# A change to a kernel

A Trainium2 kernel in Tile. Each change is traced through the code before it is run; then its result is given, and at the end why.

## The inputs

From the reference program:

~~~python
D_MODEL = 1024
BATCH = 1
SEQ = 1024
DEPTH = 1
GDN_HEADS = 8
GDN_HEAD_DIM = 128
GDN_WIDTH = GDN_HEADS * GDN_HEAD_DIM
CONV_K = 5
GLA_HEADS = 4
GLA_KEY_DIM = D_MODEL // 2
GLA_VAL_DIM = D_MODEL
GLA_HEAD_K = GLA_KEY_DIM // GLA_HEADS
GLA_HEAD_V = GLA_VAL_DIM // GLA_HEADS
GLA_GATE_RANK = 16
GLA_GATE_NORMALIZER = 16.0
CHUNK = 64
NORM_EPS = 1e-6
IN_SIZES = [
    3 * GDN_WIDTH,
    GDN_WIDTH,
    GDN_HEADS,
    GDN_HEADS,
    GDN_HEADS,
    GDN_HEADS,
    GLA_KEY_DIM,
    GLA_KEY_DIM,
    GLA_VAL_DIM,
    GLA_VAL_DIM,
    GLA_GATE_RANK,
    GLA_GATE_RANK,
    D_MODEL,
    D_MODEL,
]
N_IN = int(sum(IN_SIZES))
IN_SPLITS = [int(s) for s in np.cumsum(IN_SIZES)[:-1]]
kernel_name = "bidir_gdn_gla_gated_hybrid"
_drawn_inputs = setup_inputs
def setup_inputs(seed: int = 0) -> dict:
    key = jax.random.key(seed)
    ks = jax.random.split(key, 20)
    L, D = DEPTH, D_MODEL
    def nrm(k, shape, scale):
        return jax.random.normal(k, shape, jnp.float32) * scale
    def dt_bias(k):
        u = jax.random.uniform(k, (L, GDN_HEADS), jnp.float32)
        dt = jnp.exp(u * (math.log(0.1) - math.log(0.001)) + math.log(0.001))
        return dt + jnp.log(-jnp.expm1(-dt))
    def a_log(k):
        return jnp.log(jax.random.uniform(k, (L, GDN_HEADS), jnp.float32, 1.0, 16.0))
    return {
        "x": nrm(ks[0], (BATCH, SEQ, D), 1.0),
        "ln_pre_w": 1.0 + nrm(ks[1], (L, D), 0.02),
        "w_in": nrm(ks[2], (L, D, N_IN), D ** -0.5),
        "conv_w": nrm(ks[3], (L, CONV_K, 3 * GDN_WIDTH), CONV_K ** -0.5),
        "a_log_fwd": a_log(ks[4]),
        "a_log_bwd": a_log(ks[5]),
        "dt_bias_fwd": dt_bias(ks[6]),
        "dt_bias_bwd": dt_bias(ks[7]),
        "gdn_norm_w": 1.0 + nrm(ks[8], (L, GDN_HEAD_DIM), 0.02),
        "w_proj_gdn": nrm(ks[9], (L, GDN_WIDTH, D), GDN_WIDTH ** -0.5),
        "gk_w2_fwd": nrm(ks[10], (L, GLA_GATE_RANK, GLA_KEY_DIM), GLA_GATE_RANK ** -0.5),
        "gk_b2_fwd": nrm(ks[11], (L, GLA_KEY_DIM), 0.01),
        "gk_w2_bwd": nrm(ks[12], (L, GLA_GATE_RANK, GLA_KEY_DIM), GLA_GATE_RANK ** -0.5),
        "gk_b2_bwd": nrm(ks[13], (L, GLA_KEY_DIM), 0.01),
        "gla_norm_w": 1.0 + nrm(ks[14], (L, GLA_HEAD_V), 0.02),
        "w_proj_gla": nrm(ks[15], (L, GLA_VAL_DIM, D), GLA_VAL_DIM ** -0.5),
        "w_out": nrm(ks[16], (L, D, D), D ** -0.5),
        "ln_post_w": 1.0 + nrm(ks[17], (L, D), 0.02),
    }
def setup_inputs(seed=0):
    import zlib
    import numpy as np
    out = dict(_drawn_inputs(seed))
    spreads = {}
    factors = {'gdn_norm_w': 21.851,
     'gk_b2_fwd': 25.664,
     'gk_b2_bwd': 26.59,
     'gla_norm_w': 23.866,
     'ln_post_w': 12.016}
    for name, (base, spread) in spreads.items():
        noise = np.random.default_rng([zlib.crc32(name.encode()), seed]).standard_normal(out[name].shape)
        drawn = base * np.exp(spread * noise) if base else spread * noise
        out[name] = __import__('jax').numpy.asarray(drawn.astype(out[name].dtype))
    for name, factor in factors.items():
        out[name] = (out[name] * factor).astype(out[name].dtype)
    return out
~~~

## The kernel

This version passes the check below. Parts that the changes do not touch are left out, as marked.

~~~python
from contextlib import ExitStack, contextmanager
import concourse.bass as bass
import concourse.tile as tile
from concourse import mybir
from concourse._compat import with_exitstack
from concourse.act_sets import SETS
F32 = mybir.dt.float32
F32R = mybir.dt.float32r
AF = mybir.ActivationFunctionType
ALU = mybir.AluOpType
P = 128
T = 1024
D = 1024
NT = T // P
KD = D // P
KH = KD // 2
HA = 8
HB = 4
EPS = 1e-6
C_Z = 3072
C_AB = 4096
C_QB = 4128
C_KB = 4640
C_VB = 5152
C_GB = 6176
C_R = 7200
C_GA = 7232
C_GBT = 8256
WRAW, WSPLIT, XS, XP = 2, 4, 4, 3
A_ORDER = (1, 0, 2)
X_POOL = (1, 3, 5, 7)
LO_POOL = "azqv"
GA_AHEAD, GA_HEAD = 2, 2
GDN_FILL = [0, 0, 0, 0, 0, 0, 0, 13]
GLA_FILL = [1, 1, 1]
EXP_LN = [t.name for t in SETS].index("natural_log_exp_and_others")
SILU = [t.name for t in SETS].index("silu_and_others")
SQRT = [t.name for t in SETS].index("sqrt_and_others")
P_HEAD = 100000
P_Z = 115000
P_Y = 10000
P_DT = 12000
P_FILL = 10000000
CONSTS = {}
def const_array():
    import numpy as np
    k = np.arange(P)[:, None]
    i = np.arange(P)[None, :]
    f = lambda m: m.astype(np.float32)
    parts = {}
    parts["ident"] = f(k == i)
    parts["iu"] = f(k <= i)
    parts["il"] = f(k >= i)
    parts["su"] = f(k > i)
    parts["sl"] = f(k < i)
    cf = np.where(i >= 64, f((k >= 64) & (k <= i)), -f((k > i) & (k <= 63)))
    cb = np.where(i < 64, f((k >= i) & (k <= 63)), -f((k >= 64) & (k < i)))
    lo, hi = f(k <= 63), f(k >= 64)
    parts["cf"] = np.concatenate([cf, lo[:, :1], hi[:, :1]], 1) / 16.0
    parts["cb"] = np.concatenate([cb, hi[:, :1], lo[:, :1]], 1) / 16.0
    p = np.arange(P)
    half = (p % 32) // 16
    r = np.arange(32)[None, :, None]
    s = np.arange(16)[None, None, :]
    parts["yinit"] = f(r == 2 * s + half[:, None, None]).reshape(P, 512)
    off = 0
    for n, a in parts.items():
        CONSTS[n] = (off, a.shape[1])
        off += a.shape[1]
    return np.ascontiguousarray(np.concatenate(list(parts.values()), 1), dtype=np.float32)
@with_exitstack
def layer_kernel(
    ctx: ExitStack,
    tc: tile.TileContext,
    x, ln_pre_w, w_in, conv_w, a_log_fwd, a_log_bwd, dt_bias_fwd, dt_bias_bwd,
    gdn_norm_w, w_proj_gdn, gk_w2_fwd, gk_b2_fwd, gk_w2_bwd, gk_b2_bwd,
    gla_norm_w, w_proj_gla, w_out, ln_post_w, consts, out,
):
    nc = tc.nc
    x, out, w_in = x[0], out[0], w_in[0]
    w_proj_gdn, w_proj_gla, w_out = w_proj_gdn[0], w_proj_gla[0], w_out[0]
    conv_w = conv_w[0]
    PS = bass.MemoryType.PSUM
    const = ctx.enter_context(tc.tile_pool(name="const", bufs=1))
    small = ctx.enter_context(tc.tile_pool(name="small", bufs=2))
    wpool = ctx.enter_context(tc.tile_pool(name="wpool", bufs=2))
    gpool = ctx.enter_context(tc.tile_pool(name="gpool", bufs=2))
    hpool = ctx.enter_context(tc.tile_pool(name="hpool", bufs=1))
    dram = ctx.enter_context(tc.tile_pool(name="dram", bufs=1, space=bass.MemoryType.DRAM))
    pj = ctx.enter_context(tc.tile_pool(name="pj", bufs=2, space=PS))
    pg = ctx.enter_context(tc.tile_pool(name="pg", bufs=2, space=PS))
    psc = ctx.enter_context(tc.tile_pool(name="psc", bufs=1, space=PS))
    pacc = ctx.enter_context(tc.tile_pool(name="pacc", bufs=1, space=PS))
    @contextmanager
    def at(priority):
        before = tc.cur_priority
        tc.cur_priority = priority
        yield
        tc.cur_priority = before
    def bank(pool, tag, name):
        return pool.tile([P, 512], F32, tag=tag, name=name)
    def pool_mul(o, a, b):
        nc.vector.tensor_tensor(o, a, b, op=ALU.mult)
    def pool_add(o, a, b):
        nc.vector.tensor_tensor(o, a, b, op=ALU.add)
    def half(t):
        return slice(t * 512, t * 512 + 512)
    def by128(t):
        return t.rearrange("p (n i) -> p n i", i=P)
    def mm3(ps, lh, ll, rh, rl, n):
        steps = [(a, b, k) for k in range(n) for a, b in ((lh, rh), (lh, rl), (ll, rh))]
        for s, (a, b, k) in enumerate(steps):
            nc.tensor.matmul(ps, lhsT=a(k), rhs=b(k), start=(s == 0), stop=(s == len(steps) - 1))
    gdn_w = const.tile([P, 1], F32, name="gdn_w")
    gla_w = const.tile([P, 2], F32, name="gla_w")
    eps_t = {}
    for n, e in (("e6", EPS), ("eq", EPS * EPS * P), ("one", 1.0)):
        eps_t[n] = const.tile([P, 1], F32, name=f"eps_{n}")
        nc.gpsimd.memset(eps_t[n], e)
    hh = [hpool.tile([P, KD, 512], F32R, name=f"hh{i}") for i in range(2)]
    hl = [hpool.tile([P, KD, 512], F32R, name=f"hl{i}") for i in range(2)]
    oa_d, ob_d = (dram.tile([P, KD, T], F32, name=f"o{n}_d") for n in "ab")
    eg_d = dram.tile([2, HA, T], F32, name="eg_d")
    cr_d = dram.tile([HA, 2, T], F32, name="cr_d")
    z_d = dram.tile([P, HA, T], F32, name="z_d")
    r_d = dram.tile([32, T], F32, name="r_d")
    r3_d = dram.tile([2, 3, 17, T], F32, name="r3_d")
    w3_d = dram.tile([2, 3, 17, HB, 2, P], F32, name="w3_d")
    gt_d = [dram.tile([P, KD, T], F32, name=f"gt_d{i}") for i in range(2)]
    def split(src, hi, lo):
        nc.scalar.copy(hi, src)
        nc.vector.tensor_tensor(lo, src, hi.bitcast(F32), op=ALU.subtract)
    def load_w(src, cols, name, g):
        n = sum(w for _, w, _ in cols)
        kn = 512 // n
        raw = wpool.tile([P, kn, n], F32, tag="wraw", name=f"raw_{name}_{g}", bufs=WRAW)
        v = src.rearrange("(k p) n -> p k n", p=P)[:, g * kn:(g + 1) * kn]
        for c, w, to in cols:
            nc.sync.dma_start(raw[:, :, to:to + w], v[:, :, c:c + w])
        hi = wpool.tile([P, kn, n], F32R, tag="whi", name=f"hi_{name}_{g}", bufs=WSPLIT)
        lo = wpool.tile([P, kn, n], F32R, tag="wlo", name=f"lo_{name}_{g}", bufs=WSPLIT)
        i = nc.scalar.copy(hi, raw)
        if name == "sm":
            tc.keep_in_program_order(i)
        if name[0] in LO_POOL:
            nc.gpsimd.tensor_tensor(lo, raw, hi.bitcast(F32), op=ALU.subtract)
        else:
# ... lines 148 to 153 left out
    def plan_gates(place, n):
        gate_at[place] = [left.pop(0) for _ in range(min(n, len(left)))]
        plan.extend(gate_of(i) for i in gate_at[place])
# ... lines 157 to 175 left out
    def load_ahead():
        while len(loaded) < min(used[0] + WSPLIT, len(halves)):
            n_, src_, cols_, g_ = halves[len(loaded)]
            loaded.append(load_w(src_, cols_, n_, g_))
    def next_w(name, g):
        u = used[0]
        assert halves[u][0] == name and halves[u][3] == g, (halves[u], name)
        load_ahead()
        used[0] += 1
        return loaded[u]
# ... lines 186 to 200 left out
    def piece(ps, hi, lo, src, th, g, kn, cols=slice(0, 512)):
        for k in range(kn):
            kk = g * kn + k
            for a, b in ((hi, src[0]), (hi, src[1]), (lo, src[0])):
                nc.tensor.matmul(ps[:, cols], lhsT=a[:, k, :], rhs=b[th][:, kk, cols],
                                 start=kk == 0 and a is hi and b is src[0],
                                 stop=kk == KD - 1 and a is lo)
    def project(name, evac, src=None):
        ps = [bank(pj, "pj", f"pj_{name}_{th}") for th in range(2)]
        for g in range(2):
            hi, lo = next_w(name, g)
            for th in range(2):
                piece(ps[th], hi, lo, src or (hh, hl), th, g, KH)
        for th in range(2):
            evac(th, ps[th])
    def in_steps(name, ps, gn):
        w = [next_w(name, g) for g in range(gn)]
        def step(th, cols):
            for g in range(gn):
                piece(ps[th], *w[g], (hh, hl), th, g, KD // gn, cols)
        return [lambda th=th, c=c: step(th, slice(c, c + 256)) for th in range(2) for c in (0, 256)]
    def project_out(name, dst):
        def evac(th, ps):
            for c in range(2):
                g_ = gpool.tile([P, 256], F32, tag="gt", name=f"g{name}_{th}_{c}")
                nc.scalar.copy(g_, ps[:, 256 * c:256 * c + 256])
                nc.sync.dma_start(dst[:, half(th)][:, 256 * c:256 * c + 256], g_)
        project(name, evac)
    def gates(place):
        for i in gate_at[place]:
            project_out(f"t{i}", gt_d[i // KD][:, i % KD])
    mconst_cm = tc.tile_pool(name="mconst", bufs=1)
    mconst = mconst_cm.__enter__()
    o_y, _ = CONSTS["yinit"]
    o_c, _ = CONSTS["cf"]
    call = mconst.tile([P, CONSTS["su"][0]], F32, name="call")
    cw = mconst.tile([P, 24, 5], F32, name="cw")
    def cst(n):
        o, w = CONSTS[n]
        return call[:, o:o + w]
    ident = cst("ident")
    mask = (cst("iu"), cst("il"))
    oi, _ = CONSTS["iu"]
    mask2 = call[:, oi:oi + 256].rearrange("p (d i) -> p d i", d=2)
    def table(n):
        tc.keep_in_program_order(nc.scalar.add_instruction(mybir.InstLoadActFuncSet(
            name=nc.get_next_instruction_name(), engine=mybir.EngineType.Activation, ins=[], outs=[],
            act_func_set_id=n)))
    def exp_ln_table():
        table(EXP_LN)
    table(SQRT)
    with tc.tile_pool(name="xpool", bufs=2) as xpool:
        xt = [xpool.tile([P, D], F32, tag="xt", name=f"xt{t}", bufs=NT) for t in range(NT)]
        wpre = xpool.tile([P, D], F32, tag="wpre", name="wpre", bufs=1)
        cwn = xpool.tile([5, 3 * D], F32, name="cwn", tag="cwn", bufs=1)
        for t in range(4):
            nc.sync.dma_start(xt[t], x[t * P:(t + 1) * P, :])
            if t == 0:
                nc.sync.dma_start(wpre, ln_pre_w.broadcast_to([P, D]))
                nc.sync.dma_start(call, consts[:, :CONSTS["su"][0]])
        r_x = {}
        def stats(t):
            sq = xpool.tile([P, D], F32, tag="xq", name=f"sq{t}")
            ss, r = (xpool.tile([P, 1], F32, tag=n, name=f"{n}{t}", bufs=NT) for n in ("ssx", "rx"))
            i = nc.scalar.activation(sq, xt[t], AF.Square, accum_out=ss)
            if t < 4:
                tc.keep_in_program_order(i)
            tc.keep_in_program_order(nc.scalar.activation(r, ss, AF.Sqrt, bias=eps_t["e6"][:, 0:1], scale=1.0 / D))
            nc.vector.reciprocal(r, r)
            r_x[t] = r
        pts = {}
        def scaled(t):
            xs = xpool.tile([P, D], F32, tag="xs", name=f"xs{t}", bufs=XS)
            if t in X_POOL:
                nc.gpsimd.tensor_tensor(xs, xt[t], wpre, op=ALU.mult)
                nc.vector.tensor_scalar(xs, xs, r_x[t], None, op0=ALU.mult)
            else:
                nc.vector.scalar_tensor_tensor(xs, xt[t], r_x[t], wpre, op0=ALU.mult, op1=ALU.mult)
            pts[t] = [bank(*((psc, f"s{g}") if t % 2 else (pg, "g")), f"pt{t}_{g}") for g in range(2)]
            for g in range(2):
                for j in range(4):
                    k = 4 * g + j
                    nc.tensor.transpose(pts[t][g][:, j * P:(j + 1) * P], xs[:, k * P:(k + 1) * P], ident)
        def halves_of(t):
            for g in range(2):
                sl = (slice(None), slice(4 * g, 4 * g + 4), slice((t % 4) * P, (t % 4 + 1) * P))
                split(by128(pts[t][g]), hh[t // 4][sl], hl[t // 4][sl])
        for t in range(4):
            stats(t)
        load_ahead()
        for t in range(4):
            scaled(t)
            if t > 0:
                halves_of(t - 1)
        for t in range(4, NT):
            nc.sync.dma_start(xt[t], x[t * P:(t + 1) * P, :])
        nc.sync.dma_start(cwn, conv_w)
        nc.sync.dma_start(gdn_w, gdn_norm_w.rearrange("a p -> p a"))
        nc.sync.dma_start(gla_w, gla_norm_w.rearrange("a (e p) -> p (a e)", p=P))
        halves_of(3)
        for t in range(4, NT):
            stats(t)
            scaled(t)
            if t > 4:
                halves_of(t - 1)
        halves_of(NT - 1)
        ps_sm = [pacc.tile([64, 512], F32, tag=f"o{th}", name=f"pj_sm_{th}") for th in range(2)]
        ps_a = [bank(pj, "pj", f"pj_first_{th}") for th in range(2)]
        sm_steps = in_steps("sm", ps_sm, 1)
        a_steps = in_steps(f"a{A_ORDER[0]}_0", ps_a, 2)
        for i in range(4):
            sm_steps[i]()
            if i < 2:
                a_steps[i]()
        pcw = bank(pg, "g", "pcw")
        for t in range(24):
            nc.tensor.transpose(pcw[:, 5 * t:5 * t + 5], cwn[:, t * P:(t + 1) * P], ident[:5, :5])
        nc.vector.tensor_copy(cw, pcw[:, :120].rearrange("p (t k) -> p t k", k=5))
    SC = [P, 2, HA, NT]
    be = mconst.tile(SC, F32, name="be")
    nb = mconst.tile(SC, F32, name="nb")
    ev = mconst.tile([P, 2, 3, HA, NT], F32, name="ev")
    nE = mconst.tile(SC, F32, name="nE")
    def scan_gates(pool):
        ta_, tb_, tc_ = (pool.tile([P, 512], F32, tag="t2", name=f"scr{i}", bufs=4) for i in range(3))
        part = lambda t, o, n: t[:, o * P:(o + n) * P]
        v4 = lambda t: t.rearrange("p (d h n) -> p d h n", h=HA, n=NT)
        alog = tc_[:, 0:2 * HA].rearrange("p (d h) -> p d h", h=HA)
        dtb = tc_[:, 2 * HA:4 * HA].rearrange("p (d h) -> p d h", h=HA)
        for d, (al, dt) in enumerate(((a_log_fwd, dt_bias_fwd), (a_log_bwd, dt_bias_bwd))):
            nc.scalar.dma_start(alog[:, d, :], al.broadcast_to([P, HA]))
            nc.scalar.dma_start(dtb[:, d, :], dt.broadcast_to([P, HA]))
        smT = pool.tile([64, T], F32, tag="osq", name="smT", bufs=1)
        stl = pool.tile([P, 2, P], F32, tag="stl", name="stl", bufs=1)
        nc.scalar.dma_start(stl, consts[:, CONSTS["su"][0]:CONSTS["su"][0] + 2 * P].rearrange("p (d i) -> p d i", d=2))
        mid = pool.tile([P, 2, 130], F32, tag="t2", name="mid", bufs=4)
        nc.scalar.dma_start(mid, consts[:, o_c:o_c + 260].rearrange("p (d i) -> p d i", d=2))
        strict = [stl[:, d] for d in range(2)]
        ones = part(tb_, 3, 1)
        nc.gpsimd.memset(ones, 1.0)
        for th in range(2):
            nc.vector.tensor_copy(smT[:, half(th)], ps_sm[th])
        nc.sync.dma_start(r_d, smT[0:32])
        pab = bank(pg, "g", "pab")
        for n in range(NT):
            nc.tensor.transpose(pab[:, n * 32:(n + 1) * 32], smT[32:64, n * P:(n + 1) * P], ident[32:64, 32:64])
        ab = v4(part(ta_, 0, 2))
        nc.vector.tensor_copy(ab, pab[:, :256].rearrange("p (n q h) -> p q h n", q=4, h=HA))
        fl = lambda t: t.rearrange("p d h n -> p (d h n)")
        exp_ln_table()
        av = v4(part(tb_, 0, 1))
        nc.vector.tensor_tensor(av, ab[:, 0:2], dtb.unsqueeze(3).broadcast_to(SC), op=ALU.add)
        sp = v4(part(tb_, 1, 1))
        lb = v4(part(tc_, 1, 1))
        for o, v in ((sp, av), (lb, ab[:, 2:4])):
            nc.scalar.activation(o, v, AF.Abs)
            nc.scalar.activation(o, o, AF.Exp, scale=-1.0)
            nc.scalar.activation(o, o, AF.Ln, bias=eps_t["one"][:, 0:1])
        nc.vector.scalar_tensor_tensor(fl(sp), fl(av), 0.0, fl(sp), op0=ALU.max, op1=ALU.add)
        nc.vector.scalar_tensor_tensor(fl(lb), fl(ab[:, 2:4]), 0.0, fl(lb), op0=ALU.min, op1=ALU.subtract)
        nc.scalar.activation(be, lb, AF.Exp)
        nc.scalar.activation(alog, alog, AF.Exp)
        lg = v4(part(tb_, 2, 1))
        nc.vector.tensor_tensor(lg, sp, alog.unsqueeze(3).broadcast_to(SC), op=ALU.mult)
        nc.vector.tensor_scalar(lg, lg, -1.0, None, op0=ALU.mult)
        psg = bank(pg, "g", "psg")
        for d in range(2):
            rhs = lg[:, d].rearrange("p h n -> p (h n)")
            for q, m in enumerate((mask[d], strict[d], ones)):
                o = (d * 3 + q) * 64
                nc.tensor.matmul(psg[:, o:o + 64], lhsT=m, rhs=rhs, start=True, stop=True)
            o = 384 + d * 64
            nc.tensor.matmul(psg[:, o:o + 64], lhsT=mid[:, d, :P], rhs=rhs, start=True, stop=True)
        nc.scalar.activation(ev, psg[:, :384].rearrange("p (d q h n) -> p d q h n", d=2, q=3, h=HA), AF.Exp)
        nc.vector.tensor_scalar(nE, ev[:, :, 0], -1.0, None, op0=ALU.mult)
        cm = part(ta_, 0, 1)
        nc.vector.tensor_scalar(cm, psg[:, 384:512], 16.0, None, op0=ALU.mult)
        nc.vector.tensor_tensor(fl(nb), fl(lb), cm, op=ALU.subtract)
        peg = bank(pg, "g", "peg")
        for d in range(2):
            nc.tensor.transpose(peg[:64, d * P:(d + 1) * P], ev[:, d, 0].rearrange("p h n -> p (h n)"), ident)
            nc.tensor.transpose(peg[:64, (2 + d) * P:(3 + d) * P], cm[:, d * 64:d * 64 + 64], ident)
        eg = pool.tile([64, 4, P], F32, tag="t2", name="eg", bufs=4)
        nc.vector.tensor_copy(eg.rearrange("p d i -> p (d i)"), peg[:64])
        for d in range(2):
            nc.sync.dma_start(eg_d[d].rearrange("h (n i) -> (h n) i", i=P), eg[:, d])
            for h in range(HA):
                nc.sync.dma_start(cr_d[h, d].rearrange("(n i) -> n i", i=P), eg[h * NT:(h + 1) * NT, 2 + d])
    def finish(o_ps, wcol, rs, zs, o, dst, kc):
        pool_mul(zs, rs, zs)
        for sl, ps in o_ps:
            nc.vector.scalar_tensor_tensor(o[:, sl], ps, wcol, zs[:, sl], op0=ALU.mult, op1=ALU.mult)
        nc.sync.dma_start(dst[:, kc], o)
    def rs_of(sq, pair, lhsT, eps, name, banks):
        for i, b in enumerate(banks):
            pm = bank(*b, f"pm_{name}_{i}")
            if pair is None:
                nc.tensor.matmul(pm, lhsT=lhsT, rhs=sq[:, half(i)], start=True, stop=True)
            else:
                split(sq[:, half(i)], *pair)
                nc.tensor.matmul(pm, lhsT=lhsT, rhs=pair[0], start=True, stop=False)
                nc.tensor.matmul(pm, lhsT=lhsT, rhs=pair[1], start=False, stop=True)
            nc.scalar.activation(sq[:, half(i)], pm, AF.Ln, bias=eps_t[eps][:, 0:1])
        return nc.scalar.activation(sq, sq, AF.Exp, scale=-0.5)
    U = 2 * NT
    FW, BW = slice(0, NT), slice(NT, U)
    B32 = lambda b: slice(32 * b, 32 * b + 32)
    H64 = (slice(0, 64), slice(64, 128))
    def gdn_project(h, pool):
        a = [pool.tile([P, T], F32, tag=f"a{j}", name=f"{'qkv'[j]}{h}", bufs=2) for j in range(3)]
        silu = lambda t: tc.keep_in_program_order(nc.scalar.activation(t, t, AF.Silu))
        for j in A_ORDER:
            xp = pool.tile([P, T + 4], F32, tag="xp", name=f"xp{j}_{h}", bufs=XP)
            nc.gpsimd.memset(xp[:, 0:2], 0.0)
            nc.gpsimd.memset(xp[:, T + 2:T + 4], 0.0)
            evac = lambda th, ps: nc.scalar.copy(xp[:, 2 + th * 512:2 + th * 512 + 512], ps)
            if h == 0 and j == A_ORDER[0]:
                evac(0, ps_a[0])
                for i in range(2, 4):
                    a_steps[i]()
                evac(1, ps_a[1])
            else:
                project(f"a{j}_{h}", evac)
            ct = j * 8 + h
            if j == 0:
                nc.scalar.mul(a[j], xp[:, 0:T], cw[:, ct, 0:1])
            else:
                nc.vector.tensor_scalar(a[j], xp[:, 0:T], cw[:, ct, 0:1], None, op0=ALU.mult)
            for k in range(1, 5):
                nc.vector.scalar_tensor_tensor(a[j], xp[:, k:k + T], cw[:, ct, k:k + 1], a[j], op0=ALU.mult, op1=ALU.add)
            if h == 0 and j == A_ORDER[0]:
                table(SILU)
                silu(a[j])
                exp_ln_table()
        if h == 0:
            table(SILU)
            for j in A_ORDER[1:]:
                silu(a[j])
            exp_ln_table()
            with at(P_FILL):
                project_out("z0", z_d[:, 0])
            return a
        project_out(f"z{h}", z_d[:, h])
        zs[h - 1] = gdn_z(h - 1, pool)
        table(SILU)
        for t in a + [zs[h - 1]]:
            silu(t)
        exp_ln_table()
        return a
    zs = {}
    def gla_stacks(pool):
        t2 = lambda n, dt=F32: pool.tile([64, 512], dt, tag="t2", name=n, bufs=4)
        w2 = t2("w2")
        nc.gpsimd.memset(w2, 0.0)
        zero = t2("zero")
        nc.gpsimd.memset(zero, 0.0)
        for d, (w, b) in enumerate(((gk_w2_fwd, gk_b2_fwd), (gk_w2_bwd, gk_b2_bwd))):
            nc.sync.dma_start(w2[32 * d:32 * d + 16, :], w[0])
            nc.sync.dma_start(w2[32 * d + 16:32 * d + 17, :], b)
        wh, wl = t2("w2h", F32R), t2("w2l", F32R)
        split(w2, wh, wl)
        heads = lambda t: t.rearrange("r (h c) -> r h c", h=HB)
        for d in range(2):
            rows = slice(32 * d, 32 * d + 17)
            for i, w in enumerate((wh, wh, wl)):
                nc.sync.dma_start(w3_d[d, i, :, :, d], heads(w[rows].bitcast(F32)))
                nc.sync.dma_start(w3_d[d, i, :, :, 1 - d], heads(zero[0:17]))
        for th in range(2):
            r = t2(f"r{th}")
            nc.gpsimd.memset(r, 1.0)
            for d in range(2):
                nc.sync.dma_start(r[32 * d:32 * d + 16], r_d[16 * d:16 * d + 16, half(th)])
            rh, rl = t2(f"r{th}h", F32R), t2(f"r{th}l", F32R)
            split(r, rh, rl)
            for d in range(2):
                for i, a in enumerate((rh, rl, rh)):
                    nc.sync.dma_start(r3_d[d, i, :, half(th)], a[32 * d:32 * d + 17].bitcast(F32))
    def gdn_z(h, pool):
        z = pool.tile([P, T], F32, tag="zs", name=f"zs{h}", bufs=1)
        nc.sync.dma_start(z, z_d[:, h])
        return z
    def gdn_decay(h, pool):
        dt = pool.tile([P, U, P], F32, tag="dt", name=f"dt{h}", bufs=2)
        nc.sync.dma_start(dt.rearrange("p u i -> p (u i)"),
                          cr_d[h:h + 1].rearrange("h d t -> h (d t)").broadcast_to([P, 2 * T]))
        for d in range(2):
            s = 1 - 2 * d
            us = slice(d * NT, (d + 1) * NT)
            nc.gpsimd.affine_select(dt[:, us], dt[:, us], pattern=[[0, NT], [s, P]], compare_op=ALU.is_ge,
                                    fill=-1e30, base=0, channel_multiplier=-s)
        return dt
    def gdn_inverse(h, pool, sm, qkv, dt):
        qT, kT, vT = qkv
        t2 = lambda n, shape: pool.tile(shape, F32, tag="t2", name=f"{n}{h}", bufs=4)
        ktok = pool.tile([P, T], F32, tag="ktok", name=f"ktok{h}", bufs=2)
        vtok = vT
        n2 = sm.tile([P, NT], F32, tag="n2", name=f"n2_{h}")
        for g in range(2):
            pk = bank(pg, "g", f"pk{h}_{g}")
            for j in range(4):
                n = 4 * g + j
                nc.tensor.transpose(pk[:, j * P:(j + 1) * P], kT[:, n * P:(n + 1) * P], ident)
            nc.scalar.copy(ktok[:, half(g)], pk)
            for j in range(4):
                n = 4 * g + j
                sq = pk[:, j * P:(j + 1) * P]
                nc.scalar.activation(sq, sq, AF.Square, accum_out=n2[:, n:n + 1])
        rk2 = sm.tile([P, NT], F32, tag="rk2", name=f"rk2_{h}")
        nk = sm.tile([P, NT], F32, tag="nk", name=f"nk_{h}")
        nc.vector.tensor_scalar(n2, n2, EPS, None, op0=ALU.add)
        nc.vector.reciprocal(rk2, n2)
        c1 = sm.tile([P, 2, NT], F32, tag="c1", name=f"c1_{h}")
        c2 = sm.tile([P, 2, NT], F32, tag="c2", name=f"c2_{h}")
        tc.keep_in_program_order(nc.scalar.activation(nk, n2, AF.Ln))
        bias = sm.tile([P, 2, NT], F32, tag="bias", name=f"bias_{h}")
        nc.vector.tensor_tensor(bias, nb[:, :, h], nk.unsqueeze(1).broadcast_to([P, 2, NT]), op=ALU.subtract)
        nc.vector.tensor_tensor(c1, be[:, :, h], rk2.unsqueeze(1).broadcast_to([P, 2, NT]), op=ALU.mult)
        nc.vector.tensor_tensor(c2, c1, ev[:, :, 1, h], op=ALU.mult)
        for g in range(2):
            for d in range(2):
                for n in range(4 * g, 4 * g + 4):
                    u = d * NT + n
                    nc.scalar.activation(dt[:, u], dt[:, u], AF.Exp, bias=bias[:, d, n:n + 1])
        um = pool.tile([P, U, P], F32, tag="um", name=f"um{h}", bufs=2)
        for g in range(2):
            pk = bank(pg, "g", f"pgr{h}_{g}")
            for j in range(4):
                ns = slice((4 * g + j) * P, (4 * g + j + 1) * P)
                nc.tensor.matmul(pk[:, j * P:(j + 1) * P], lhsT=kT[:, ns], rhs=kT[:, ns], start=True, stop=True)
            for d in range(2):
                us = slice(d * NT + 4 * g, d * NT + 4 * g + 4)
                nc.vector.tensor_tensor(um[:, us], by128(pk), dt[:, us], op=ALU.mult)
        ul = t2("ul", [P, 32, U])
        uc = t2("uc", [P, NT, 32])
        for b in range(4):
            nc.scalar.copy(ul[B32(b), :, FW], um[B32(b), FW, B32(b)].rearrange("p u i -> p i u"))
            nc.vector.transpose(uc[B32(b)], um[B32(b), BW, B32(b)])
        nc.vector.tensor_copy(ul[:, :, BW], uc.rearrange("p u i -> p i u"))
        ul2 = pool.tile([P, 32, 32], F32, tag="ul2", name=f"ulb{h}", bufs=1)
        nc.vector.transpose(ul2, ul.unsqueeze(2).broadcast_to([P, 32, 2, U]))
        yl = t2("yl", [P, 32, 16])
        nc.gpsimd.dma_start(yl.rearrange("p r s -> p (r s)"), consts[:, o_y:o_y + 512])
        for i in range(31, 0, -1):
            for par in range(2):
# ... lines 545 to 548 left out
                tmp = sm.tile([P, 31 * 8], F32, tag=f"tmp{par}", name=f"tmp{h}_{i}_{par}", bufs=1)
# ... lines 550 to 553 left out
                nc.vector.tensor_tensor(yv[:, 0:i], yv[:, 0:i], tv, op=ALU.subtract)
        yt = t2("yt", [P, 16, 32])
        nc.vector.tensor_copy(yt, yl.rearrange("p r s -> p s r"))
        yt2 = t2("ytb", [P, 16, 2, 16])
        nc.vector.transpose(yt2.rearrange("p s h u -> p (s h u)"), yt.rearrange("p s r -> p (s r)"))
        yq = t2("yq", [P, U, 32])
        nc.vector.tensor_copy(yq.rearrange("p u (s h) -> p s h u", h=2), yt2)
        xq = t2("xq", [P, U, 32])
        nc.vector.transpose(xq.rearrange("p u i -> p (u i)"), yq.rearrange("p u i -> p (u i)"))
        ysrc = lambda d: yq if d == 0 else xq
        xsrc = lambda d: xq if d == 0 else yq
        us_of = (FW, BW)
        for d in range(2):
            for b in range(4):
                nc.scalar.copy(um[B32(b), us_of[d], B32(b)], ysrc(d)[B32(b), us_of[d], :])
        xa = t2("xa", [P, NT, 64])
        nc.gpsimd.memset(xa, 0.0)
        nc.vector.tensor_copy(xa[B32(0), :, 0:32], xq[B32(0), FW, :])
# ... lines 572 to 576 left out
        for d in range(2):
            for a, e in pairs[d]:
                for n in range(NT):
                    u = d * NT + n
                    nc.tensor.matmul(p1[B32(e), n * 32:n * 32 + 32], lhsT=um[B32(a), u, B32(e)],
                                     rhs=xsrc(d)[B32(a), u, :], start=True, stop=True)
        p1s = t2("p1s", [P, NT, 32])
        nc.vector.tensor_scalar(p1s.rearrange("p n i -> p (n i)"), p1[:, :256], -1.0, None, op0=ALU.mult)
        py = bank(pg, "g", f"py_{h}")
        for d in range(2):
            for a, e in pairs[d]:
                for n in range(NT):
                    u = d * NT + n
                    nc.tensor.matmul(py[B32(a), n * 32:n * 32 + 32], lhsT=p1s[B32(e), n, :],
                                     rhs=um[B32(e), u, B32(e)], start=True, stop=True)
        px = bank(pg, "g", f"px_{h}")
        for d, e in ((0, 1), (1, 2)):
            for n in range(NT):
                u = d * NT + n
                nc.tensor.matmul(px[B32(e), n * 32:n * 32 + 32], lhsT=um[B32(e), u, B32(e)],
                                 rhs=p1s[B32(e), n, :], start=True, stop=True)
        v32 = lambda ps: ps[:, :256].rearrange("p (n i) -> p n i", i=32)
        for d in range(2):
# ... lines 600 to 604 left out
        for d in range(2):
            a, e = H64[d], H64[1 - d]
            for n in range(NT):
                nc.tensor.matmul(p2[e, n * 64:n * 64 + 64], lhsT=um[a, d * NT + n, e], rhs=xa[a, n, :],
                                 start=True, stop=True)
        p2s = t2("p2s", [P, NT, 64])
        nc.scalar.mul(p2s.rearrange("p n i -> p (n i)"), p2, -1.0)
        p3 = bank(pg, "g", f"p3_{h}")
        for d in range(2):
            a, e = H64[d], H64[1 - d]
            for n in range(NT):
                nc.tensor.matmul(p3[a, n * 64:n * 64 + 64], lhsT=p2s[e, n, :], rhs=um[e, d * NT + n, e],
                                 start=True, stop=True)
        for d in range(2):
            a, e = H64[d], H64[1 - d]
# ... lines 620 to 628 left out
        for g in range(2):
            pk = bank(pg, "g", f"pkq{h}_{g}")
            for j in range(4):
                ns = slice((4 * g + j) * P, (4 * g + j + 1) * P)
                nc.tensor.matmul(pk[:, j * P:(j + 1) * P], lhsT=kT[:, ns], rhs=qT[:, ns], start=True, stop=True)
            for d in range(2):
                us = slice(d * NT + 4 * g, d * NT + 4 * g + 4)
                nc.vector.tensor_tensor(dt[:, us], by128(pk), dt[:, us], op=ALU.mult)
        return dt, um, ktok, vtok, c2
    def gdn_scan(h, pool, sm, qkv, dt, um, ktok, vtok, c2):
        qT, kT, _ = qkv
        qes = []
        for d in range(2):
            qe = pool.tile([P, T], F32, tag="qe", name=f"qe{d}_{h}", bufs=2)
# ... lines 643 to 645 left out
        osq = pool.tile([P, T], F32, tag="osq", name=f"osq{h}", bufs=1)
        nc.scalar.activation(osq, qT, AF.Square, scale=P * EPS ** 0.5)
        po = [bank(pacc, f"o{g}", f"po{h}_{g}") for g in range(2)]
        po_n = lambda n: po[n // 4][:, (n % 4) * P:(n % 4 + 1) * P]
        S = [None, None]
# ... lines 651 to 655 left out
        def add_o(n, lhsT, rhs):
            b = n // 4
            count[b] += 1
            nc.tensor.matmul(po_n(n), lhsT=lhsT, rhs=rhs, start=count[b] == 1, stop=count[b] == len(todo[b]))
        for s in range(NT):
# ... lines 661 to 663 left out
            for d, n in un:
# ... lines 665 to 667 left out
                else:
                    nc.tensor.matmul(pc[d][:, 0:P], lhsT=kT[:, ns], rhs=S[d], start=True, stop=True)
                    r[d] = sm.tile([P, P], F32, tag=f"r{d}", name=f"r{h}_{d}_{s}", bufs=1)
                    nc.vector.scalar_tensor_tensor(r[d], pc[d][:, 0:P], nE[:, d, h, n:n + 1], vtok[:, ns],
                                                   op0=ALU.mult, op1=ALU.add)
            for d, n in un:
                nc.tensor.matmul(pc[d][:, P:2 * P], lhsT=um[:, d * NT + n], rhs=r[d], start=True, stop=True)
                if s < NT - 1:
                    vd[d] = sm.tile([P, P], F32, tag=f"vd{d}", name=f"vd{h}_{d}_{s}", bufs=1)
                    nc.vector.tensor_scalar(vd[d], pc[d][:, P:2 * P], c2[:, d, n:n + 1], None, op0=ALU.mult)
                vn[d] = sm.tile([P, P], F32, tag=f"vn{d}", name=f"vn{h}_{d}_{s}", bufs=1)
                nc.scalar.copy(vn[d], pc[d][:, P:2 * P])
            S0 = list(S)
            if s < NT - 1:
                for d, n in un:
                    ns = slice(n * P, (n + 1) * P)
                    nc.tensor.matmul(pc[d][:, 2 * P:3 * P], lhsT=ktok[:, ns], rhs=vd[d], start=True, stop=True)
                    S[d] = sm.tile([P, P], F32, tag=f"S{d}", name=f"S{h}_{d}_{s}")
                    if s == 0:
# ... lines 687 to 700 left out
        o = pool.tile([P, T], F32, tag="qe", name=f"o{h}", bufs=2)
# ... lines 702 to 706 left out
    with tc.tile_pool(name="gdn", bufs=1) as pool, tc.tile_pool(name="gdns", bufs=2) as sm:
        scan_gates(pool)
        o128 = mconst.tile([P, P], F32, name="o128")
        nc.gpsimd.memset(o128, 1.0 / 128)
        with at(P_HEAD):
            dt = gdn_decay(0, pool)
        qkv = gdn_project(0, pool)
        for h in range(HA):
            with at(P_HEAD * (h + 1) + P_Y):
                inv = gdn_inverse(h, pool, sm, qkv, dt)
            if h < HA - 1:
                with at(P_HEAD * (h + 1) + P_DT):
                    dt = gdn_decay(h + 1, pool)
            cur = qkv
            with at(P_FILL + P_HEAD * (h + 1)):
                if h < HA - 1:
                    qkv = gdn_project(h + 1, pool)
            with at(P_FILL + P_HEAD * (h + 1)):
                gates(("gdn", h))
# ... lines 726 to 731 left out
    def gla_project(h, pool):
        qk = [pool.tile([P, T], F32, tag=f"qk{j}", name=f"qk{j}_b{h}", bufs=1) for j in range(2)]
        project(f"q{h}", lambda th, ps: nc.scalar.mul(qk[0][:, half(th)], ps, P ** -0.5))
        project(f"k{h}", lambda th, ps: nc.vector.tensor_copy(qk[1][:, half(th)], ps))
        return qk
    def gla_values(h, pool):
        vt = pool.tile([P, NT, 256], F32, tag="vt", name=f"vt{h}", bufs=1)
        for th in range(2):
            def evac(b, ps):
                n = 4 * th + 2 * b
                (nc.scalar.copy, nc.vector.tensor_copy)[b](vt[:, n:n + 2].rearrange("p n e -> p (n e)"), ps)
            project_tokens(f"v{h}_{th}", th, evac)
        return vt
    def gla_gates(h, pool):
        gs = pool.tile([P, 2, T], F32, tag="gs", name=f"gs{h}", bufs=1)
        for e in range(2):
            project(f"g{h}_{e}", lambda th, ps: nc.scalar.copy(gs[:, e, half(th)], ps))
        return gs
    def gla_t8(h, pool, n):
        return pool.tile([P, U, P], F32, tag="t8", name=f"{n}{h}", bufs=4)
    def gla_decay(h, pool, sm, r3, w3):
        gk = gla_t8(h, pool, "gk")
        for g in range(4):
            pz = bank(pg, "g", f"pz{h}_{g}")
            for j in range(2):
                n = 2 * g + j
                nc.tensor.matmul(pz[:, j * 256:(j + 1) * 256], lhsT=r3[:, n * P:(n + 1) * P],
                                 rhs=w3[:, h * 256:(h + 1) * 256], start=True, stop=True)
            e = sm.tile([P, 512], F32, tag="ge", name=f"ge{h}_{g}")
            nc.scalar.activation(e, pz, AF.Abs)
# ... lines 762 to 766 left out
    def gla_keys(h, pool, sm, gk, qk, cg):
        qT, kT = qk
        qq, kk = gla_t8(h, pool, "qq"), gla_t8(h, pool, "kk")
        ex = sm.tile([P, U, 2], F32, tag="ex", name=f"ex{h}")
        for d in range(2):
            for n0, cnt in ((0, 3), (3, 3), (6, 2)):
                pc = bank(pg, "g", f"pc{h}_{d}_{n0}")
                pcv = pc[:, :cnt * 130].rearrange("p (u i) -> p u i", i=130)
                for j in range(cnt):
                    u = d * NT + n0 + j
                    nc.tensor.matmul(pcv[:, j, :], lhsT=gk[:, 2 * (n0 + j) + d], rhs=cg[:, d], start=True, stop=True)
                us = slice(d * NT + n0, d * NT + n0 + cnt)
                cs = slice(n0 * P, (n0 + cnt) * P)
                e1 = sm.tile([P, 3 * P], F32, tag="e1", name=f"e1_{h}_{d}_{n0}")
                e2 = sm.tile([P, 3 * P], F32, tag="e2", name=f"e2_{h}_{d}_{n0}", bufs=1)
# ... lines 782 to 788 left out
        cd = sm.tile([P, U], F32, tag="cd", name=f"cd{h}")
# ... lines 790 to 799 left out
        am = pool.tile([P, NT, P], F32, tag="am", name=f"am_b{h}", bufs=1)
        for g in range(4):
            pa = bank(pg, "g", f"pa{h}_{g}")
            pav = pa.rearrange("p (n d i) -> p n d i", n=2, d=2)
            for j in range(2):
                for d in range(2):
                    u = d * NT + 2 * g + j
                    nc.tensor.matmul(pav[:, j, d], lhsT=kk[:, u], rhs=qq[:, u], start=True, stop=True)
            ta = sm.tile([P, 2, 2, P], F32, tag="ta", name=f"ta{h}_{g}")
            nc.vector.tensor_tensor(ta, pav, mask2.unsqueeze(1).broadcast_to([P, 2, 2, P]), op=ALU.mult)
            pool_add(am[:, 2 * g:2 * g + 2], ta[:, :, 0], ta[:, :, 1])
        return qq, kk, cd, ktok, am
    def gla_scan(h, pool, sm, o256, vt, gs, qq, kk, cd, ktok, am):
        sb = pool.tile([P, U, 256], F32, tag="sb", name=f"sb{h}", bufs=1)
        for s in range(NT - 1):
            for d in range(2):
# ... lines 816 to 818 left out
                p_s = bank(psc, f"s{d}", f"psb{h}_{u}")
                nc.tensor.matmul(p_s[:, :256], lhsT=ktok[:, u], rhs=vt[:, n], start=True, stop=True)
                nc.scalar.mul(sb[:, nx], p_s[:, :256], cd[:, u:u + 1])
                if s > 0:
# ... lines 823 to 829 left out
        for g in range(2):
# ... lines 831 to 843 left out
            ob_tile = lambda e, n, dt=F32: pool.tile([P, 512], dt, tag=f"ob{e}", name=f"ob{h}_{g}_{n}", bufs=1)
            sq = [pool.tile([P, 512], F32, tag=f"sq{e}", name=f"sq{e}_{h}_{g}", bufs=1) for e in range(2)]
# ... lines 846 to 853 left out
    late_cm = tc.tile_pool(name="late", bufs=2 * GA_AHEAD, side="right")
    late = late_cm.__enter__()
    gates_a = []
    def gate_a(m, where, tag="ga", bufs=2 * GA_AHEAD):
        ga = []
        for th in range(2):
            g_ = where.tile([P, 512], F32, tag=tag, name=f"ga{m}_{th}", bufs=bufs)
            nc.sync.dma_start(g_, gt_d[0][:, m, half(th)])
            i = nc.scalar.activation(g_, g_, AF.Sigmoid)
            tc.keep_in_program_order(i)
            ga.append(g_)
        return ga
    with tc.tile_pool(name="gla", bufs=1) as pool, tc.tile_pool(name="glas", bufs=2) as sm:
        r3 = pool.tile([102, T], F32R, name="r3")
        nc.scalar.dma_start(r3.bitcast(F32), r3_d.rearrange("d i r t -> (d i r) t"))
        w3 = pool.tile([102, HB * 256], F32R, name="w3")
        nc.scalar.dma_start(w3.bitcast(F32), w3_d.rearrange("d i r h e c -> (d i r) (h e c)"))
        o256 = pool.tile([P, P], F32R, name="o256")
        one = gpool.tile([P, 256], F32, name="one", tag="gt")
        nc.gpsimd.memset(one, 1.0 / 256)
        nc.gpsimd.tensor_copy(o256, one[:, :P])
        cg = pool.tile([P, 2, 130], F32, name="cg")
        nc.scalar.dma_start(cg, consts[:, o_c:o_c + 260].rearrange("p (d i) -> p d i", d=2))
        for h in range(HB):
            if h == 0:
# ... lines 879 to 894 left out
        def load_pair(dst, src, pool, tag):
            for k in range(KD):
                for th in range(2):
                    st = pool.tile([P, 512], F32, tag=tag, name=f"st_{k}_{th}", bufs=2)
                    nc.scalar.dma_start(st, src[:, k, half(th)])
                    split(st, dst[0][th][:, k, :], dst[1][th][:, k, :])
        load_pair((hh, hl), oa_d, sm, "ge")
    mconst_cm.__exit__(None, None, None)
    fp = ctx.enter_context(tc.tile_pool(name="fp", bufs=1))
# ... lines 904 to 907 left out
        def evac_a(th, ps):
            with at(0):
                nc.vector.tensor_tensor(ga[th], ga[th], ps, op=ALU.mult)
            nc.sync.dma_start(gt_d[0][:, m, half(th)], ga[th])
        project(f"y0_{m}", evac_a)
    late_cm.__exit__(None, None, None)
    big = lambda n, dt=F32R: fp.tile([P, KD, 512], dt, tag="ob", name=n, bufs=4)
# ... lines 915 to 918 left out
    def load_wo(c, hi, lo):
        for k in range(KD):
            raw = wpool.tile([P, 512], F32, tag="wraw", name=f"raw_o{c}_{k}", bufs=WRAW)
            nc.sync.dma_start(raw, wov[:, k, c * 512:(c + 1) * 512])
            split(raw, hi[:, k, :], lo[:, k, :])
        wo[c] = hi, lo
    for m in range(KD):
        def evac_b(th, ps):
            ya = fp.tile([P, 512], F32, tag="ya", name=f"ya{m}_{th}", bufs=2)
            nc.sync.dma_start(ya, gt_d[0][:, m, half(th)])
            gb = fp.tile([P, 512], F32, tag="gb", name=f"gb{m}_{th}", bufs=2)
            nc.sync.dma_start(gb, gt_d[1][:, m, half(th)])
            nc.scalar.activation(gb, gb, AF.Sigmoid)
            nc.vector.tensor_tensor(gb, gb, ps, op=ALU.mult)
            pool_add(gb, gb, ya)
            split(gb, hh[th][:, m, :], hl[th][:, m, :])
        project(f"y1_{m}", evac_b, ob)
        if m == 0:
            load_wo(0, *[fp.tile([P, KD, 512], F32R, name=f"wo0_{i}") for i in range(2)])
    load_wo(1, big("wo1_0"), big("wo1_1"))
    o0 = big("o0", F32)
    xr = fp.tile([P, 4, D], F32, tag="ob", name="xr", bufs=4)
    wpost = fp.tile([P, D], F32, name="wpost")
    nc.scalar.dma_start(wpost, ln_post_w.broadcast_to([P, D]))
    ss = const.tile([P, 2, NT], F32, name="ss_out")
    def out_piece(t, c, cols, pool, tag):
        th, tt = t // 4, slice((t % 4) * P, (t % 4 + 1) * P)
        ps = pool.tile([P, 512], F32, tag=tag, name=f"pout{t}_{c}_{cols.start}")[:, :cols.stop - cols.start]
        mm3(ps, lambda k: hh[th][:, k, tt], lambda k: hl[th][:, k, tt],
            lambda k: wo[c][0][:, k, cols], lambda k: wo[c][1][:, k, cols], KD)
        return ps
    def squares(ps, acc, name):
        junk = fp.tile([P, 512], F32, tag="gb", name=f"oj{name}", bufs=2)
        nc.scalar.activation(junk[:, :ps.shape[-1]], ps, AF.Square, accum_out=acc)
# ... lines 953 to 957 left out
    for t in range(NT):
        xv = xr[:, t % 4, :]
        nc.sync.dma_start(xv, x[t * P:(t + 1) * P, :])
        ot = fp.tile([P, 512], F32, tag="ya", bufs=2, name=f"ot{t}")
# ... lines 962 to 969 left out
        r = small.tile([P, 1], F32, tag="rx", name=f"ro{t}")
# ... lines 971 to 975 left out
_INS = ['x', 'ln_pre_w', 'w_in', 'conv_w', 'a_log_fwd', 'a_log_bwd', 'dt_bias_fwd', 'dt_bias_bwd',
        'gdn_norm_w', 'w_proj_gdn', 'gk_w2_fwd', 'gk_b2_fwd', 'gk_w2_bwd', 'gk_b2_bwd',
        'gla_norm_w', 'w_proj_gla', 'w_out', 'ln_post_w']
_OUTS = [((1, 1024, 1024), 'float32')]
def kernel(**inputs):
# ... lines 981 to 987 left out
    given = {n: _np.ascontiguousarray(inputs[n]) for n in _INS}
    given["consts"] = const_array()
    for name, a in given.items():
        arrays[f"in_{name}_dram"] = a
        args.append(nc.dram_tensor(f"in_{name}_dram", a.shape, _mybir.dt.from_np(a.dtype), kind="ExternalInput").ap())
    for i, (shape, dtype) in enumerate(_OUTS):
        dt = _mybir.dt.from_np(_np.dtype(dtype))
        args.append(nc.dram_tensor(f"out_{i}_dram", shape, dt, kind="ExternalOutput").ap())
# ... lines 996 to 1000 left out
~~~

## The check

Each version is built for the chip and then run in the instruction-level simulator with its race detector on. The run must end, and the outputs must be finite and agree with the reference within bounds. A version can fail by a data race, a semaphore race, a deadlock, NaN or inf, wrong values, a read of memory that it has not written, or a refusal by the build. The simulator fills memory that was never written with NaN and refuses most reads of bytes that still belong to an earlier tile. Tile gives a tile its slot at its first write; tiles of one tag take their slots in the order in which the code first writes them, while other ready work may be reordered; a deadlock over slots is found when the kernel is built.

## Change 1, to the kernel above

~~~diff
--- before.py
+++ after.py
@@ -26,7 +26,8 @@
 C_R = 7200
 C_GA = 7232
 C_GBT = 8256
-WRAW, WSPLIT, XS, XP = 2, 4, 4, 3
+WRAW, WSPLIT, XS, XP = 2, 4, 4, 2
+A_BUFS = (2, 3, 3)
 A_ORDER = (1, 0, 2)
 X_POOL = (1, 3, 5, 7)
 LO_POOL = "azqv"
@@ -331,7 +332,7 @@
             nc.scalar.dma_start(alog[:, d, :], al.broadcast_to([P, HA]))
             nc.scalar.dma_start(dtb[:, d, :], dt.broadcast_to([P, HA]))
         smT = pool.tile([64, T], F32, tag="osq", name="smT", bufs=1)
-        stl = pool.tile([P, 2, P], F32, tag="stl", name="stl", bufs=1)
+        stl = pool.tile([P, 2, P], F32, tag="t2", name="stl", bufs=4)
         nc.scalar.dma_start(stl, consts[:, CONSTS["su"][0]:CONSTS["su"][0] + 2 * P].rearrange("p (d i) -> p d i", d=2))
         mid = pool.tile([P, 2, 130], F32, tag="t2", name="mid", bufs=4)
         nc.scalar.dma_start(mid, consts[:, o_c:o_c + 260].rearrange("p (d i) -> p d i", d=2))
@@ -407,7 +408,7 @@
     B32 = lambda b: slice(32 * b, 32 * b + 32)
     H64 = (slice(0, 64), slice(64, 128))
     def gdn_project(h, pool):
-        a = [pool.tile([P, T], F32, tag=f"a{j}", name=f"{'qkv'[j]}{h}", bufs=2) for j in range(3)]
+        a = [pool.tile([P, T], F32, tag=f"a{j}", name=f"{'qkv'[j]}{h}", bufs=A_BUFS[j]) for j in range(3)]
         silu = lambda t: tc.keep_in_program_order(nc.scalar.activation(t, t, AF.Silu))
         for j in A_ORDER:
             xp = pool.tile([P, T + 4], F32, tag="xp", name=f"xp{j}_{h}", bufs=XP)
~~~

### Trace

1. Hunks in order.
- Constants: `XP` goes from 3 to 2 (tag `xp`); new `A_BUFS = (2, 3, 3)`.
- `stl` in `scan_gates` leaves its own tag `stl` (bufs=1) for tag `t2`, bufs=4, in pool `gdn`.
- `gdn_project`: tags `a0`, `a1`, `a2` get 2, 3, 3 slots instead of 2, 2, 2.
- No PSUM bank, hand-written semaphore, shape or index changes.

2. Tag `xp` with two slots. Per head the order is j = 1, 0, 2. The third xp (j=2) needs the slot of j=1. That tile is read by `tensor_scalar(a[j], xp[:, 0:T], ...)` and four `scalar_tensor_tensor` lines, all issued before the j=2 memset. They need only that tile, `cw` and an `a1` slot. Could the release need something later? With three `a1` slots, head 0 has one free at once. For head h, the oldest `a1` tile belongs to h-3, whose readers are inverse and scan of h-3, traced earlier. The wait points backwards, so this closes.

3. Tags `a1`, `a2` with three slots. k of head h+1 is written while k of head h is being read; a third slot only loosens a wait. `vtok = vT` stays in its own slot. Each tag is requested only on this line, with one count per tag. This closes.

4. Space, since the kernel is nearly full. `a1`, `a2` add 2 × 4096 = 8192 B; `xp` gives back 4112; `stl` gives back 1024. Net +3056 B.
Outside the GDN pools: hh/hl 65536, wpool 4096 + 8192 + 8192 = 20480, gpool 2048, mconst 1536 + 480 + 512 + 512 + 1536 + 512 + 512 = 5600, const and small about 288. That is 93952.
Pool `gdn`: a 32768, xp 8224, dt 16384, um 16384, ktok 8192, t2 8192, ul2 4096, qe 8192, osq 4096, zs 4096 = 110624.
Pool `gdns`, printed tiles: 192 + 384 + 1984 + 3072 + 2048 = 7680.
Total 212256 B. The Trainium skill's SBUF page gives about 208 KiB usable, 212992 B. The printed tiles leave 736 B. gdn_scan is partly left out and may hold another small tile, so space is tight but no printed line exceeds it.

5. Tag `t2` in `scan_gates`. Slot size is the largest tile, 2048 B; `stl` is 2 × 128 × 4 = 1024 B and fits. Slots go by first write, so the first writes are listed in code order:
- `tc_`: `nc.scalar.dma_start(alog[:, d, :], ...)`, first.
- `stl`: DMA from `consts`, second (new here).
- `mid`: DMA from `consts`, third.
- `tb_`: `nc.gpsimd.memset(ones, 1.0)`, fourth.
- `ta_`: `nc.vector.tensor_copy(ab, pab...)`, fifth.
- `eg`: `tensor_copy(eg..., peg[:64])`, sixth.
Before the change `ta_` was fourth and took the last free slot. Now it needs one of the first four back.

6. Question: can any of the four be released before `ta_` is written?
- `tc_` holds `alog`, `dtb` and `lb`. `dtb` is read with `ab[:, 0:2]`; `lb` is written from `ab[:, 2:4]` and last read in `tensor_tensor(fl(nb), fl(lb), cm, ...)`, where `cm` itself lies in `ta_`. It needs `ta_`.
- `stl` is read through `strict[d]` by `nc.tensor.matmul(psg..., lhsT=m, rhs=rhs)`. rhs is `lg`, made from `sp`, from `av`, from `ab[:, 0:2]` in `ta_`. It needs `ta_`.
- `mid` is read by `lhsT=mid[:, d, :P]` with the same rhs. It needs `ta_`.
- `tb_` holds `av`, `sp`, `lg` and `ones`; all but `ones` are computed after `ab`, and `ones` is read by the psg matmul. It needs `ta_`.
No slot comes free without `ab`, and `ab` cannot be written without a slot.

7. Could another order save it? Reordering other ready work does not help, because first writes of one tag keep code order. An earlier write of `ta_` does not exist: its only users are `ab` and `cm`, and `cm` is later. `scan_gates(pool)` is the first call in the pool, so no older `t2` tile would give back a slot. Which free slot is chosen does not matter, as all four holders are live.

8. `eg`, sixth, would have been fine: after the psg matmuls `stl` and `mid` are dead. The code never gets there. The contents of `stl` would also be right, since `strict` still points at the same tile.

9. Weighing. The wait of `ta_` on a slot held by `tc_`, `stl`, `mid` and `tb_`, each waiting on `ab`, is certain on every schedule and is found while building. A lack of space is possible only through unseen tiles, with 736 B left. Buffer counts of `a` and `xp` show no fault. The forecast is a slot deadlock at `tensor_copy(ab, ...)`.

Verdict before the run: it deadlocks (chance of passing: 3 in 100).

### Result

The version deadlocked.

~~~text
DeadlockException: Deadlock detected!
Tile scr0_540 (needed by I-565, InstTensorCopy from kernel.py::349) is waiting for a slot of tag 't2' of pool 'gdn' (bufs=4); all of that tag's slots are held by mid_550, scr1_541, scr2_542, stl_548.
Tile zs1_2630 (needed by I-2631, InstDMACopy from kernel.py::481) is waiting for a slot of tag 'zs' of pool 'gdn' (bufs=1); all of that tag's slots are held by zs0_1652.
Tile osq1_2644 (needed by I-2645, InstActivation from kernel.py::648) is waiting for a slot of tag 'osq' of pool 'gdn' (bufs=1); all of that tag's slots are held by osq0_1666.
Tile q2_2337 (needed by I-2479, InstActivation from kernel.py::427) is waiting for a slot of tag 'a0' of pool 'gdn' (bufs=2); all of that tag's slots are held by q0_628, q1_1359.
Tile xp0_3_3390 (needed by I-3391, InstMemset from kernel.py::415) is waiting for a slot of tag 'xp' of pool 'gdn' (bufs=2); all of that tag's slots are held by xp0_2_2412, xp1_3_3318.
Tile k3_3316 (needed by I-3385, InstTensorScalarPtr from kernel.py::429) is waiting for a slot of tag 'a1' of pool 'gdn' (bufs=3); all of that tag's slots are held by k0_629, k1_1360, k2_2338.
Tile pj_a2_3_0_3465 (needed by I-3473, InstMatmult from kernel.py::206) is waiting for a slot of tag 'pj' of pool 'pj' (bufs=2); all of that tag's slots are held by pj_a0_3_0_3393, pj_a0_3_1_3394.
Tile hi_a1_4_0_3499 (needed by I-3501, InstTensorCopy from kernel.py::143) is waiting for a slot of tag 'whi' of pool 'wpool' (bufs=4); all of that tag's slots are held by hi_a2_3_0_3355, hi_a2_3_1_3397, hi_z3_0_3427, hi_z3_1_3469.
Tile raw_a0_4_0_3566 (needed by I-3567, InstDMACopy from kernel.py::140) is waiting for a slot of tag 'wraw' of pool 'wpool' (bufs=2); all of that tag's slots are held by raw_a1_4_0_3497, raw_a1_4_1_3536.
If the tiles on a line above must be live at the same time, raise bufs= for their tag or give some of them another tag.
  line 997, in kernel: with _tile.TileContext(nc) as tc:
~~~

## Trying a fix

Steps 5 and 6 found it: `scr0_540` is `ta_`, wanted by I-565, and the four `t2` holders `mid_550`, `scr1_541`, `scr2_542`, `stl_548` all wait on `ab` inside it. `stl` needs a slot outside `t2`; `ul2` is idle during `scan_gates` and costs no space.

~~~diff
--- before.py
+++ after.py
@@ -333,5 +333,5 @@
             nc.scalar.dma_start(dtb[:, d, :], dt.broadcast_to([P, HA]))
         smT = pool.tile([64, T], F32, tag="osq", name="smT", bufs=1)
-        stl = pool.tile([P, 2, P], F32, tag="t2", name="stl", bufs=4)
+        stl = pool.tile([P, 2, P], F32, tag="ul2", name="stl", bufs=1)
         nc.scalar.dma_start(stl, consts[:, CONSTS["su"][0]:CONSTS["su"][0] + 2 * P].rearrange("p (d i) -> p d i", d=2))
         mid = pool.tile([P, 2, 130], F32, tag="t2", name="mid", bufs=4)
~~~

`ta_` again takes the fourth `t2` slot, and `eg` can wait for a finished scratch tile. `stl` needs 1024 B of the 4096 B slot of `ul2`; head 0 writes `ul2` only after the psg matmuls, on which `nb` and `dt` depend, so no cycle arises. The total stays 212256 B, whereas a tag of its own would make 213280 B. Tiles on left-out lines and the two `xp` slots are the remaining risks. Chance of passing: 87 in 100.

The patched version passed the check.

The patched version passed, so the slot deadlock is gone; it was not run on a chip. The patch cures the fault for the check. It gives up neither the buffer counts nor the saved tag. "The total stays 212256 B" omits the padding of `xp` rows to 4128 B: the printed tiles make 212288 B, and a tag of its own would make 213312 B.

## Why change 1 failed

The rule comes from the text of the check: a tile gets its slot at its first write, and tiles of one tag are first written in code order. A tag therefore needs one slot more than the tiles that stay live until the next one is written. In the passing kernel `stl` had its own tag, so `ta_` took the fourth slot of `t2` without waiting.

On a chip. The build stops while the instructions are being ordered, so no program exists and nothing reaches a chip.

The trace in hindsight. Steps 5 to 7 decided it and hold.

Step 4 is slightly false in "The printed tiles leave 736 B": a 4112 B `xp` row pads to 4128 B at 32 B granularity, so the total is 212288 B and roughly 500 to 700 B remain. By the same padding `xp` gives back 4128 B, not 4112, and the net rise is 3040 B, not 3056. The sum counts printed tiles only, and lines of `gdn_inverse` as well as of `gdn_scan` are left out. The patched version keeps `A_BUFS = (2, 3, 3)` and `XP` of 2, so its pass settles the space doubt and the buffer counts of steps 2 and 3.

To carry over. When a tile is added to a shared tag, list that tag's tiles in order of first write and check, wherever all slots are held, that one holder can be released without the next tile's data. If none can, raise `bufs=` where space allows, or move a tile to another tag. To cost no space, that tag's slot must be large enough; it must be free when the tile is first written or come free without that tile's data, and the tile must be released without the data of the tile that takes the slot next.
